# FFN down-projection: partial sums leave PSUM through ScalarE copies and are added into the residual by accumulating GpSimd DMAs

A Trainium2 kernel in raw Bass, reviewed for correctness before it was run.

## The reference

~~~python
import math
import jax, jax.numpy as jnp
from jax import lax
import numpy as np
D_MODEL = 2048
BATCH = 1
SEQ = 256
DEPTH = 2
CHUNK = 64
N_EVEN = (DEPTH + 1) // 2
N_ODD = DEPTH // 2
A_HEADS = 8
A_DK = 128
A_DV = 128
A_WIDTH = A_HEADS * A_DV
B_GROUPS = 8
B_GROUP_DIM = 128
B_WIDTH = B_GROUPS * B_GROUP_DIM
SGU_BLOCK = 128
AB_IN = 4 * A_WIDTH + 2 * B_WIDTH
AB_MIX = A_WIDTH + B_WIDTH
C_HEADS = 32
C_KV_HEADS = 4
C_GROUP = C_HEADS // C_KV_HEADS
HEAD_DIM = 64
WINDOW = 128
WINDOW_CHUNKS = WINDOW // CHUNK
KW = WINDOW_CHUNKS * CHUNK
QKV_DIM = (C_HEADS + 2 * C_KV_HEADS) * HEAD_DIM
ATTN_SCALE = HEAD_DIM ** -0.5
NUM_BUCKETS = 32
MAX_DISTANCE = 128
D_FF = -(-8 * D_MODEL // (3 * 256)) * 256
EPS = 1e-6
kernel_name = "hybrid_hgrn2_sgu_swa_sink_trunk"
def rms_norm(x, w):
    xf = x.astype(jnp.float32)
    y = xf * lax.rsqrt(jnp.mean(xf * xf, axis=-1, keepdims=True) + EPS)
    return (y * w.astype(jnp.float32)).astype(x.dtype)
def hgrn2_lower_bounds(lb_raw):
    cs = jnp.cumsum(jax.nn.softmax(lb_raw.astype(jnp.float32), axis=0), axis=0)
    return cs - cs[0:1]
def hgrn2_scan(q_raw, f_raw, i_val, lb):
    f32 = jnp.float32
    b_, s_, _ = q_raw.shape
    n_c = s_ // CHUNK
    q = jax.nn.silu(q_raw.astype(f32))
    fr = f_raw.astype(f32)
    log_f = jnp.logaddexp(jnp.log(lb), jnp.log1p(-lb) + jax.nn.log_sigmoid(fr))
    k = (1.0 - lb) * jax.nn.sigmoid(-fr)
    def to_chunks(t, d):
        return t.reshape(b_, n_c, CHUNK, A_HEADS, d).transpose(1, 0, 2, 3, 4)
    qc = to_chunks(q, A_DK)
    kc = to_chunks(k, A_DK)
    gc = to_chunks(log_f, A_DK)
    vc = to_chunks(i_val.astype(f32), A_DV)
    causal = jnp.tril(jnp.ones((CHUNK, CHUNK), dtype=bool))
    def step(state, inp):
        q_t, k_t, g_t, v_t = inp
        G = jnp.cumsum(g_t, axis=1)
        o_inter = jnp.einsum('blhk,bhkv->blhv', q_t * jnp.exp(G), state)
        diff = G[:, :, None] - G[:, None, :]
        decay = jnp.exp(jnp.where(causal[None, :, :, None, None], diff, -jnp.inf))
        att = jnp.einsum('bthk,bshk,btshk->bhts', q_t, k_t, decay)
        o_intra = jnp.einsum('bhts,bshv->bthv', att, v_t)
        G_last = G[:, -1]
        k_dec = k_t * jnp.exp(G_last[:, None] - G)
        new_state = jnp.exp(G_last)[..., None] * state + jnp.einsum('bshk,bshv->bhkv', k_dec, v_t)
        return new_state, o_inter + o_intra
    s0 = jnp.zeros((b_, A_HEADS, A_DK, A_DV), f32)
    _, o = lax.scan(step, s0, (qc, kc, gc, vc))
    return o.transpose(1, 0, 2, 3, 4).reshape(b_, s_, A_HEADS, A_DV)
def spatial_gating(u_raw, v_raw, v_norm, sw, sb):
    b_, s_, _ = u_raw.shape
    n_b = s_ // SGU_BLOCK
    u = jax.nn.gelu(u_raw, approximate=False)
    v = rms_norm(jax.nn.gelu(v_raw, approximate=False), v_norm)
    v = v.reshape(b_, n_b, SGU_BLOCK, B_GROUPS, B_GROUP_DIM)
    pos_chunk = jnp.arange(SGU_BLOCK) // CHUNK
    mask = pos_chunk[None, :] <= pos_chunk[:, None]
    w = jnp.where(mask[None], sw, jnp.zeros_like(sw))
    mixed = jnp.einsum('gts,bnsgc->bntgc', w, v) + sb.T[:, :, None]
    return u * mixed.reshape(b_, s_, B_WIDTH)
def even_mixer(h, w_in, lb, a_out_norm, b_v_norm, sw, sb, w_out):
    b_, s_, _ = h.shape
    proj = h @ w_in
    q_raw, f_raw, i_val, gate, u_raw, v_raw = jnp.split(
        proj, [A_WIDTH, 2 * A_WIDTH, 3 * A_WIDTH, 4 * A_WIDTH, 4 * A_WIDTH + B_WIDTH], axis=-1)
    o_a = hgrn2_scan(q_raw, f_raw, i_val, lb)
    o_a = rms_norm(o_a, a_out_norm.reshape(A_HEADS, A_DV))
    gate = jax.nn.silu(gate.astype(jnp.float32)).reshape(b_, s_, A_HEADS, A_DV)
    o_a = (o_a * gate).reshape(b_, s_, A_WIDTH).astype(h.dtype)
    o_b = spatial_gating(u_raw, v_raw, b_v_norm, sw, sb)
    return jnp.concatenate([o_a, o_b], axis=-1) @ w_out
def t5_bucket(rel):
    nb = NUM_BUCKETS // 2
    max_exact = nb // 2
    base = jnp.where(rel > 0, nb, 0)
    n = jnp.abs(rel)
    nf = jnp.maximum(n, 1).astype(jnp.float32)
    large = max_exact + (jnp.log(nf / max_exact) / math.log(MAX_DISTANCE / max_exact)
                         * (nb - max_exact)).astype(jnp.int32)
    large = jnp.minimum(large, nb - 1)
    return base + jnp.where(n < max_exact, n, large)
def band_bias(rel_bias):
    q_off = jnp.arange(CHUNK)[:, None]
    k_off = jnp.arange(KW)[None, :]
    rel = k_off - (WINDOW_CHUNKS - 1) * CHUNK - q_off
    bias = rel_bias[t5_bucket(rel)]
    return bias.transpose(2, 0, 1).reshape(C_KV_HEADS, C_GROUP, CHUNK, KW).astype(jnp.float32)
def chunk_window(t):
    n_c = t.shape[1]
    pad = [(0, 0)] * t.ndim
    parts = []
    for w in range(WINDOW_CHUNKS - 1, -1, -1):
        pad[1] = (w, 0)
        parts.append(jnp.pad(t, pad)[:, :n_c])
    return jnp.concatenate(parts, axis=2)
def window_attention(h, w_qkv, sinks, rel_bias, w_out):
    f32 = jnp.float32
    b_, s_, _ = h.shape
    n_c = s_ // CHUNK
    qkv = h @ w_qkv
    q, k, v = jnp.split(qkv, [C_HEADS * HEAD_DIM, (C_HEADS + C_KV_HEADS) * HEAD_DIM], axis=-1)
    q = q.reshape(b_, n_c, CHUNK, C_KV_HEADS, C_GROUP, HEAD_DIM)
    k = chunk_window(k.reshape(b_, n_c, CHUNK, C_KV_HEADS, HEAD_DIM))
    v = chunk_window(v.reshape(b_, n_c, CHUNK, C_KV_HEADS, HEAD_DIM))
    logits = jnp.einsum('bnqhgd,bnkhd->bnhgqk', q, k, preferred_element_type=f32) * ATTN_SCALE
    logits = logits + band_bias(rel_bias)[None, None]
    key_chunk = jnp.arange(n_c)[:, None] - (WINDOW_CHUNKS - 1) + jnp.arange(KW)[None, :] // CHUNK
    valid = key_chunk >= 0
    logits = jnp.where(valid[None, :, None, None, None, :], logits, -jnp.inf)
    sink = sinks.astype(f32).reshape(C_KV_HEADS, C_GROUP)[None, None, :, :, None]
    m = jnp.maximum(jnp.max(logits, axis=-1), sink)
    p = jnp.exp(logits - m[..., None])
    denom = jnp.sum(p, axis=-1) + jnp.exp(sink - m)
    o = jnp.einsum('bnhgqk,bnkhd->bnhgqd', p, v.astype(f32)) / denom[..., None]
    o = o.transpose(0, 1, 4, 2, 3, 5).reshape(b_, s_, C_HEADS * HEAD_DIM)
    return o.astype(h.dtype) @ w_out
def swiglu(h, w_in, w_out):
    g, u = jnp.split(h @ w_in, 2, axis=-1)
    return (jax.nn.silu(g) * u) @ w_out
def setup_inputs(seed: int = 0) -> dict:
    key = jax.random.key(seed)
    ks = jax.random.split(key, 17)
    f32 = jnp.float32
    nrm = lambda k, shape, s: jax.random.normal(k, shape, f32) * s
    return {
        "x": nrm(ks[0], (BATCH, SEQ, D_MODEL), 1.0),
        "mix_norm": 1.0 + nrm(ks[1], (DEPTH, D_MODEL), 0.02),
        "ffn_norm": 1.0 + nrm(ks[2], (DEPTH, D_MODEL), 0.02),
        "final_norm": 1.0 + nrm(ks[3], (D_MODEL,), 0.02),
        "w_ab_in": nrm(ks[4], (N_EVEN, D_MODEL, AB_IN), D_MODEL ** -0.5),
        "a_lb_raw": nrm(ks[5], (N_EVEN, A_HEADS * A_DK), 1.0),
        "a_out_norm": 1.0 + nrm(ks[6], (N_EVEN, A_WIDTH), 0.02),
        "b_v_norm": 1.0 + nrm(ks[7], (N_EVEN, B_WIDTH), 0.02),
        "b_spatial_w": nrm(ks[8], (N_EVEN, B_GROUPS, SGU_BLOCK, SGU_BLOCK), SGU_BLOCK ** -0.5),
        "b_spatial_b": 1.0 + nrm(ks[9], (N_EVEN, B_GROUPS, SGU_BLOCK), 0.1),
        "w_ab_out": nrm(ks[10], (N_EVEN, AB_MIX, D_MODEL), AB_MIX ** -0.5),
        "w_qkv": nrm(ks[11], (N_ODD, D_MODEL, QKV_DIM), D_MODEL ** -0.5),
        "c_sinks": nrm(ks[12], (N_ODD, C_HEADS), 0.5),
        "w_c_out": nrm(ks[13], (N_ODD, C_HEADS * HEAD_DIM, D_MODEL), (C_HEADS * HEAD_DIM) ** -0.5),
        "rel_bias": nrm(ks[14], (NUM_BUCKETS, C_HEADS), 0.5),
        "w_ffn_in": nrm(ks[15], (DEPTH, D_MODEL, 2 * D_FF), D_MODEL ** -0.5),
        "w_ffn_out": nrm(ks[16], (DEPTH, D_FF, D_MODEL), D_FF ** -0.5),
    }
def reference(x, mix_norm, ffn_norm, final_norm, w_ab_in, a_lb_raw, a_out_norm, b_v_norm,
              b_spatial_w, b_spatial_b, w_ab_out, w_qkv, c_sinks, w_c_out, rel_bias,
              w_ffn_in, w_ffn_out):
    lower_bounds = hgrn2_lower_bounds(a_lb_raw)
    for layer in range(DEPTH):
        idx = layer // 2
        h = rms_norm(x, mix_norm[layer])
        if layer % 2 == 0:
            mix = even_mixer(h, w_ab_in[idx], lower_bounds[idx], a_out_norm[idx], b_v_norm[idx],
                             b_spatial_w[idx], b_spatial_b[idx], w_ab_out[idx])
        else:
            mix = window_attention(h, w_qkv[idx], c_sinks[idx], rel_bias, w_c_out[idx])
        x = x + mix
        x = x + swiglu(rms_norm(x, ffn_norm[layer]), w_ffn_in[layer], w_ffn_out[layer])
    return rms_norm(x, final_norm)
_drawn_inputs = setup_inputs
def setup_inputs(seed=0):
    import zlib
    import numpy as np
    out = dict(_drawn_inputs(seed))
    spreads = {}
    factors = {'mix_norm': 2.891,
     'ffn_norm': 8.621,
     'final_norm': 25.416,
     'a_out_norm': 18.354,
     'b_v_norm': 22.985,
     'c_sinks': 179.03,
     'b_spatial_b': 3.789,
     'rel_bias': 8.0}
    for name, (base, spread) in spreads.items():
        noise = np.random.default_rng([zlib.crc32(name.encode()), seed]).standard_normal(out[name].shape)
        drawn = base * np.exp(spread * noise) if base else spread * noise
        out[name] = __import__('jax').numpy.asarray(drawn.astype(out[name].dtype))
    for name, factor in factors.items():
        out[name] = (out[name] * factor).astype(out[name].dtype)
    return out
~~~

## The kernel before

This version passed the check below.

Parts that the change does not touch are left out, as marked.

~~~python
from contextlib import ExitStack
import concourse.bass as bass
import numpy as np
from concourse import mybir
F32 = mybir.dt.float32
F32R = mybir.dt.float32r
I32 = mybir.dt.int32
ALU = mybir.AluOpType
ACT = mybir.ActivationFunctionType
AX = mybir.AxisListType
P = 128
D = 2048
T = 256
NT = T // P
KT = D // P
W = 512
GROUPS = D // W
HEADS = 8
CHUNK = 64
D_FF = 5632
FB = D_FF // W
X_PAIRS = [3, 1, 2, 3]
ABO_PAIRS = [0, 1, 2, 3]
CO_PAIRS = [1, 0, 2, 3]
LATER = [(n, k) for n in (2, 3) for k in range(0, 16, 2)]
ABO_ORDER = [(0, 8), (0, 10), (0, 12), (0, 14), (1, 8), (1, 10), (1, 12), (1, 14),
             (0, 0), (0, 2), (0, 4), (0, 6), (1, 0), (1, 2), (1, 4), (1, 6)] + LATER
CO_ORDER = [(0, 0), (0, 2), (0, 4), (0, 6), (1, 0), (1, 2), (1, 4), (1, 6),
            (0, 8), (0, 10), (1, 8), (1, 10), (0, 12), (0, 14), (1, 12), (1, 14)] + LATER
COLS = [0, 32, 16, 48]
C_KV = 4
C_HEADS = 32
HD = 64
EPS = 1e-6
LOWEST = -3.0e38
RING = 8
RAWS = 4
AB_ROUNDS = 12
R_AB = 0
R_ABO = R_AB + AB_ROUNDS
R_F0 = R_ABO + GROUPS
FFN_ROUNDS = 3 * FB
R_QKV = R_F0 + FFN_ROUNDS
QKV_ROUNDS = 5
R_CO = R_QKV + QKV_ROUNDS
R_F1 = R_CO + GROUPS
AB_COLS = [1024, 1536, 0, 512, 2048, 2560, 5120, 5632, 4096, 4608, 3072, 3584]
F_R, Q_R, I_R, V_R, U_R, GATE_R = range(0, 12, 2)
QKV_COLS = [2048, 0, 512, 1024, 1536]
LEVELS = [1, 2, 4, 8, 16, 32, 64]
C_IDENT, C_CAUSAL, C_MASK = 0, 1, 2
N_CONST = 2 + len(LEVELS)
# ... lines 53 to 63 left out
def trunk(nc, x_in, final_norm, w_ab_in, a_lb_raw, b_v_norm, w_ab_out, w_qkv, c_sinks, w_c_out,
          rel_bias, w_ffn_in, w_ffn_out, cols_in, spatial_in, consts_in, onehot_in, out):
    ctx = ExitStack()
    with ctx:
# ... lines 68 to 74 left out
        def sem(name):
            return ctx.enter_context(nc.semaphore(name))
# ... lines 77 to 107 left out
        KB = 1024
        at_mix = scratch
        E = sb("E", [P, NT, 1024], at=at_mix)
        G = sb("G", [P, NT, 1024], at=at_mix + 8 * KB)
# ... lines 112 to 115 left out
        r1 = at_mix + 32 * KB
        lf = sb("lf", [P, NT, 1024], at=r1)
        kk = sb("kk", [P, NT, 1024], at=r1 + 8 * KB)
        att = sb("att", [P, 3, 1024], at=r1)
        swT = sb("swT", [P, HEADS, P], at=bias_at + 4 * KB)
        v_a = sb("v_a", [P, NT, 1024], at=r1 + 12 * KB)
        f_raw = sb("f_raw", [P, NT, 1024], at=r1 + 16 * KB)
        q_tok = sb("q_tok", [P, NT, 1024], at=r1 + 20 * KB)
        v_b = sb("v_b", [P, NT, 1024], at=r1 + 20 * KB)
        mixB_hi = sb("mixB_hi", [P, HEADS, T], F32R, at=bias_at)
        mixB_lo = sb("mixB_lo", [P, HEADS, T], F32R, at=r1 + 20 * KB)
        o_sq = sb("o_sq", [P, NT, 1024], at=at_mix + 8 * KB)
        u_b = sb("u_b", [P, NT, 1024], at=r1 + 28 * KB)
        gate = sb("gate", [P, NT, 1024], at=r1 + 36 * KB)
        end = r1 + 44 * KB
        hid = sb("hid", [P, NT, W], at=at_mix)
        hT = [(sb(f"h{n}T_hi", [P, 4, T], F32R, at=at), sb(f"h{n}T_lo", [P, 4, T], F32R, at=at + 4 * KB))
              for n, at in enumerate((at_mix + 4 * KB, at_mix + 20 * KB))]
        fnorm = sb("fnorm", [P, D], at=at_mix + 12 * KB)
        q_c = sb("q_c", [P, 2, NT, W], at=r1)
        qT_c = sb("qT_c", [P, 2, 4, 4, CHUNK], at=r1 + 8 * KB)
        k_c = sb("k_c", [P, NT, C_KV, 2, HD], at=r1 + 16 * KB)
        kT_c = sb("kT_c", [P, C_KV, T], at=r1 + 20 * KB)
        v_c = sb("v_c", [P, 3, C_KV * HD], at=r1 + 24 * KB)
        probs = sb("probs", [P, 4, 4, P], at=r1 + 28 * KB)
        pT = sb("pT", [P, 4, 4, P], at=r1 + 36 * KB)
        assert end <= nc.sbuf_usable_end, (end, nc.sbuf_usable_end)
        rel_dram = nc.dram_tensor("rel_dram", [C_HEADS, CHUNK, 192], F32, kind="Internal").ap()
        ps = ctx.enter_context(nc.psum_tensor("ps", [P, 8, W], F32))
        PAIR = [ps[:, 2 * i:2 * i + 2, :] for i in range(4)]
        SIDE = [PAIR[2], PAIR[3]]
        flat = [pair.rearrange("p b n -> p (b n)") for pair in PAIR]
        side = flat[2:]
        ident = consts[:, C_IDENT, :]
        landed = [sem(f"landed{i}") for i in range(RAWS)]
        hi_ready, lo_ready, chunk_used = sem("hi_ready"), sem("lo_ready"), sem("chunk_used")
        x_in_s = [sem(f"x_in{i}") for i in range(GROUPS + 1)]
        const_in, mask_in, cols_in_s, sw_in, relb_in, sink_in, bvn_in = (
            sem(n) for n in ("const_in", "mask_in", "cols_in", "sw_in", "relb_in", "sink_in", "bvn_in"))
# ... lines 155 to 164 left out
        ab_read = sem("ab_read")
        f_chain = sem("f_chain")
        f_step, lf_ready = sem("f_step"), sem("lf_ready")
        kdiff_ready, k_ready = sem("kdiff_ready"), sem("k_ready")
        item_done = sem("item_done")
        side_free = [sem("side_a_free"), sem("side_b_free")]
        att_clear = sem("att_clear")
        e_ready, exp_done, scaled = sem("e_ready"), sem("exp_done"), sem("scaled")
        v_squares, v_mean, v_root, v_normed = sem("v_squares"), sem("v_mean"), sem("v_root"), sem("v_normed")
        v_rs = sem("v_rs")
        ob_ready, o_squares, o_mean, o_root, o_rs, oa_ready = (
            sem(n) for n in ("ob_ready", "o_squares", "o_mean", "o_root", "o_rs", "oa_ready"))
        mh_ready, mixT_ready = sem("mh_ready"), sem("mixT_ready")
        silu_ready, hid_ready = sem("silu_ready"), sem("hid_ready")
        ht_done, hh_ready, hT_ready = sem("ht_done"), sem("hh_ready"), sem("hT_ready")
        qkv_read = sem("qkv_read")
        v_mid_in, sink_ready = sem("v_mid_in"), sem("sink_ready")
        c_done = sem("c_done")
        kT_ready, qTc_ready = sem("kT_ready"), sem("qTc_ready")
        logit_ready, top_step, top_ready = sem("logit_ready"), sem("top_step"), sem("top_ready")
        exp_ready, sinke_ready, den_step, probs_ready = (
            sem("exp_ready"), sem("sinke_ready"), sem("den_step"), sem("probs_ready"))
        pT_ready, ch_ready, cT_ready = sem("pT_ready"), sem("ch_ready"), sem("cT_ready")
        fnorm_in, weighted, last_tile, y_dve, y_act, stored = (
            sem(n) for n in ("fnorm_in", "weighted", "last_tile", "y_dve", "y_act", "stored"))
        block = ctx.enter_context(nc.Block())
        @block.sync
        def _(sp):
            ab_w = w_ab_in[0].rearrange("(k p) n -> p k n", p=P)
            abo_w = w_ab_out[0].rearrange("(k p) n -> p k n", p=P)
            qkv_w = w_qkv[0].rearrange("(k p) n -> p k n", p=P)
            co_w = w_c_out[0].rearrange("(k p) n -> p k n", p=P)
            def load(r, s, view, k0, col):
                if not (isinstance(r, int) and r == 0 and s < RAWS):
                    sp.wait_ge(lo_ready, r * RING + (s + 1 - RAWS))
                sp.dma_start(raw[:, s % RAWS, :].rearrange("p (k n) -> p k n", k=2),
                             view[:, bass.ds(k0, 2), bass.ds(col, W)]).then_inc(landed[s % RAWS], 16)
            def load_round(r, view, col, first=0):
                for s in range(first, RING):
                    load(r, s, view, 2 * s, col)
# ... lines 205 to 223 left out
            def load_ffn(layer, base):
# ... lines 225 to 241 left out
                with sp.Fori(2, FB + 1) as m:
                    load_round(m * 3 + (base - 4), w1, (m - 1) * W)
                    load_round(m * 3 + (base - 3), w1, m * W + (D_FF - W))
                    down(m * 3 + (base - 2), m - 2)
                down(base + FFN_ROUNDS - 1, FB - 1)
            load_ffn(0, R_F0)
            for r in range(QKV_ROUNDS):
                load_round(R_QKV + r, qkv_w, QKV_COLS[r])
            load_output(R_CO, co_w, CO_ORDER)
            load_ffn(1, R_F1)
            ov = out[0].rearrange("(t p) d -> p t d", p=P)
            for t in range(NT):
                for n, (g, ready) in enumerate(((3, y_dve), (0, y_act), (2, y_dve), (1, y_act))):
                    sp.wait_ge(ready, 2 * t + n // 2 + 1)
                    sp.dma_start(ov[:, t, g * W:(g + 1) * W], x[:, t, g * W:(g + 1) * W]).then_inc(stored, 16)
            sp.wait_ge(stored, 16 * GROUPS * NT)
        @block.gpsimd
        def _(pool):
            pool.memset(ones[:, :], 1.0).then_inc(ones_set, 1)
            pool.wait_ge(ones_set, 1)
            pool.memset(swT[CHUNK:P, :, 0:CHUNK], 0.0).then_inc(swT_zeroed, 1)
        @block.scalar
        def _(act):
            def hi(r, s):
                act.wait_ge(landed[s % RAWS], r * (16 * RING // RAWS) + 16 * (s // RAWS + 1))
                if not (isinstance(r, int) and r == 0):
                    act.wait_ge(chunk_used, r * RING + (s + 1 - RING))
                act.activation(w_hi[:, s, :], raw[:, s % RAWS, :], ACT.Copy).then_inc(hi_ready, 1)
            def his(r, first, last):
                for s in range(first, last):
                    hi(r, s)
            done = [0]
            def ahead(r, s):
                for c in range(done[0], r * RING + s + 1):
                    hi(c // RING, c % RING)
                    done[0] = c + 1
            def xT_his(phase, g, banks):
                for b in range(2):
# ... lines 280 to 317 left out
            def read_round(r, fn, dst, c0):
                act.wait_ge(chunk_used, RING * (r + 1))
                for t in range(NT):
                    ins = act.activation(dst[:, t, c0:c0 + W], PAIR[r % 2][:, t, :], fn,
# ... lines 322 to 330 left out
            for r in range(1, AB_ROUNDS):
                if r == 5:
                    ahead(5, 1)
                    for t in range(NT):
                        act.wait_ge(item_done, 5 + t)
                        act.copy(qT[:, t, :], side[t]).then_inc(side_free[t], 1)
                ahead(r, 5)
                if r == 1:
# ... lines 339 to 363 left out
                if r == 3:
                    for t in range(NT):
                        act.wait_ge(item_done, t + 1)
                        act.copy(G[:, t, :], side[t]).then_inc(side_free[t], 1)
                if r >= 5:
                    for t in range(NT):
# ... lines 370 to 385 left out
            R = R_ABO
# ... lines 387 to 394 left out
            act.wait_ge(item_done, 27)
            act.copy(att[:, 2, :], side[0]).then_inc(side_free[0], 1)
            for t in range(NT):
                act.wait_ge(item_done, 28 + t)
                act.activation(o_sq[:, t, :], side[(1 + t) % 2], ACT.Square).then_inc(o_squares, 1)
                ahead(R + 1, 2 * t)
                act.wait_ge(o_mean, t + 1)
# ... lines 402 to 407 left out
                    ahead(r, s)
                    xT_his(phase, n, PAIR[pairs[n]])
                    square_group(phase, n)
            output_rounds(R_ABO, 1, ABO_PAIRS)
            def silu(f, layer, base):
                act.wait_ge(chunk_used, RING * (base + 1) if isinstance(f, int) and f == 0 else f * (3 * RING) + RING * base)
                for t in range(NT):
                    act.activation(hid[:, t, :], PAIR[0][:, t, :], ACT.Silu,
                                   scale=rstd[:, 2 * layer + 1, t:t + 1]).then_inc(silu_ready, 1)
            def hT_his(f, layer, hT_hi):
                for b in range(2):
                    act.wait_ge(ht_done, f * 2 + (2 * FB * layer + b + 1))
                    for h in range(2):
                        ins = act.copy(hT_hi[:, 2 * b + h, :], PAIR[1][:, b, h * T:(h + 1) * T])
                    ins.then_inc(hh_ready, 1)
            def ffn(layer, base):
                root(2 * layer + 1)
                act.wait_ge(rstd_ready, 2 * layer + 2)
                ahead(base + 1, 5)
                silu(0, layer, base)
                ahead(base + 2, 5)
                def block(f):
                    r = f * 3 + (base - 1)
                    his(r, 6, 8)
                    his(r + 1, 0, 1)
                    hT_his(f - 1, layer, hT[0][0])
                    his(r + 1, 1, 6)
                    silu(f, layer, base)
                    his(r + 1, 6, 8)
                    his(r + 2, 0, 8)
                    his(r + 3, 0, 4)
                with act.Fori(1, FB - 1) as f:
                    block(f)
                    his(f * 3 + (base + 2), 4, 6)
                block(FB - 1)
                hT_his(FB - 1, layer, hT[1][0])
                done[0] = (base + FFN_ROUNDS - 1) * RING + 4
                ahead(base + FFN_ROUNDS - 1, 5)
            ffn(0, R_F0)
            Q = R_QKV
            for g, (r, s, pair) in enumerate(((Q, 1, 0), (Q, 3, 1), (Q, 5, 2), (Q + 1, 0, 3))):
                ahead(r, s)
                xT_his(2, g, PAIR[pair])
                square_group(2, g)
            ahead(Q + 1, 1)
            root(2)
            def read_kv():
                act.wait_ge(chunk_used, RING * (R_QKV + 1))
                for t in range(NT):
                    keys = PAIR[0][:, t, 0:C_KV * HD].rearrange("p (j d) -> p j d", j=C_KV)
                    for half in range(2):
                        act.mul(k_c[:, t, :, half, :], keys, rstd[:, 2, t:t + 1])
                    ins = act.mul(v_c[:, t, :], PAIR[0][:, t, C_KV * HD:W], rstd[:, 2, t:t + 1])
# ... lines 461 to 464 left out
            def read_q(j):
                act.wait_ge(chunk_used, RING * (R_QKV + j + 2))
                for t in range(NT):
                    ins = act.mul(q_c[:, j % 2, t, :], PAIR[(j + 1) % 2][:, t, :], rstd[:, 2, t:t + 1])
# ... lines 469 to 479 left out
            def read_pT(j):
                act.wait_ge(c_done, c_item(j, "pT"))
                act.copy(pT[:, 2:4, :, :].rearrange("p n h q -> p (n h q)"), side[1]).then_inc(pT_ready, 1)
            def cT_his(j):
                for b in range(2):
                    act.wait_ge(c_done, c_item(j, "o"))
                    act.copy(mixT_hi[:, 4 * j:4 * j + 4, b * P:(b + 1) * P].rearrange("p k (n q) -> p n k q", n=2),
                             SIDE[0][:, b, :].rearrange("p (n k q) -> p n k q", n=2, k=4)).then_inc(ch_ready, 1)
            def read_qT(j):
                act.wait_ge(c_done, c_item(j, "qT"))
                act.copy(qT_c[:, j % 2, :, :, :].rearrange("p n k q -> p k n q"),
                         side[1].rearrange("p (k n q) -> p k n q", k=4, n=4)).then_inc(qTc_ready, 1)
            ahead(Q + 1, 5)
            act.wait_ge(rstd_ready, 3)
            read_kv()
            for j in range(C_KV):
# ... lines 496 to 502 left out
                if j >= 1:
                    ahead(r + 1, 3 if j < C_KV - 1 else 2)
                    read_pT(j - 1)
                    ahead(r + 1, 5 if j < C_KV - 1 else 3)
                    cT_his(j - 1)
            ahead(R_CO + 1, 5)
            exps(3)
            ahead(R_CO + 2, 0)
            read_pT(3)
            ahead(R_CO + 2, 1)
            cT_his(3)
            output_rounds(R_CO, 3, CO_PAIRS)
            act.dma_start(fnorm[:, :], final_norm.rearrange("(a n) -> a n", a=1).broadcast_to([P, D])).then_inc(fnorm_in, 16)
            ffn(1, R_F1)
            ahead(R_F1 + FFN_ROUNDS - 1, 7)
            act.wait_ge(squares, 2 * GROUPS * 4)
            act.activation(junk[:, 0:8], ones[:, :], ACT.Sqrt).then_inc(sqrt_loaded, 1)
            act.wait_ge(sqrt_loaded, 1)
            for g in range(GROUPS - 1):
                act.wait_ge(x_added, x_count(3, FB, g))
                square_group(4, g)
            for t in range(NT):
                act.wait_ge(x_added, x_count(3, FB, GROUPS - 2) + t + 1)
                square(4, GROUPS - 1, t)
                act.wait_ge(mean_ready, 4 + t + 1)
                act.activation(rms[:, 4, t:t + 1], rms[:, 4, t:t + 1], ACT.Sqrt).then_inc(root_ready, 1)
                act.wait_ge(rstd_ready, 4 + t + 1)
                for g in range(2):
                    c = slice(g * W, (g + 1) * W)
                    act.wait_ge(weighted, g + 1)
                    act.mul(x[:, t, c], x[:, t, c], rstd[:, 4, t:t + 1]).then_inc(y_act, 1)
        @block.vector
        def _(dve):
            def lo(r, s):
                dve.wait_ge(hi_ready, r * RING + (s + 1))
                dve.tensor_tensor(w_lo[:, s, :], raw[:, s % RAWS, :], w_hi[:, s, :], ALU.subtract).then_inc(lo_ready, 1)
            def los(r, first, last):
                for s in range(first, last):
                    lo(r, s)
            done = [0]
            def ahead(r, s):
                for c in range(done[0], r * RING + s + 1):
# ... lines 545 to 556 left out
            def norm(phase):
                dve.wait_ge(squares, 2 * GROUPS * (phase + 1))
                dve.tensor_reduce(rms[:, phase, :], ssq[:, phase, :, :], AX.X, ALU.add).then_inc(f_chain, 1)
                f_count[0] += 1
                dve.wait_ge(f_chain, f_count[0])
                dve.tensor_scalar(rms[:, phase, :], rms[:, phase, :], 1.0 / D, EPS, ALU.mult, ALU.add).then_inc(mean_ready, 1)
                dve.wait_ge(root_ready, phase + 1)
                dve.reciprocal(rstd[:, phase, :], rms[:, phase, :]).then_inc(rstd_ready, 1)
# ... lines 565 to 600 left out
            def keep(item, t, mask):
                dve.wait_ge(item_done, item + 1)
                m = consts[:, mask:mask + 1, :].bitcast(I32).broadcast_to([P, HEADS, P])
                dve.copy_predicated(att[:, t, :].rearrange("p (h t) -> p h t", h=HEADS), m,
                                    side[t].rearrange("p (h t) -> p h t", h=HEADS)).then_inc(side_free[t], 1)
            for r in range(1, AB_ROUNDS):
                if r == 4:
                    ahead(4, 0)
                    for t in range(NT):
                        dve.wait_ge(item_done, 3 + t)
                        dve.tensor_copy(kT[:, t, :], side[t]).then_inc(side_free[t], 1)
                    dve.memset(att[:, 0:2, :], 0.0).then_inc(att_clear, 1)
                if r == 5:
# ... lines 614 to 633 left out
                if r == V_R + 2:
                    dve.wait_ge(v_squares, 1)
                    dve.tensor_scalar(v_rstd[:, :, :], v_sum[:, :, :], 1.0 / 1024, EPS, ALU.mult, ALU.add).then_inc(v_mean, 1)
                    dve.wait_ge(v_root, 1)
                    after(dve.reciprocal(v_sum[:, :, :], v_rstd[:, :, :]))
# ... lines 639 to 643 left out
            R = R_ABO
# ... lines 645 to 679 left out
            dve.tensor_tensor(e1[:, :, 1, :], g1[:, :, 1, :],
                              g1[:, :, 0, CHUNK - 1:CHUNK].broadcast_to([P, HEADS, CHUNK]), ALU.add).then_inc(e_ready, 1)
            dve.wait_ge(exp_done, 15)
            dve.tensor_tensor(E[:, 0, :], E[:, 0, :], kT[:, 0, :], ALU.mult).then_inc(scaled, 1)
# ... lines 684 to 686 left out
            for t in range(NT):
                dve.wait_ge(o_squares, t + 1)
                after(dve.tensor_reduce(o_sum[:, t, :], o_sq[:, t, :].rearrange("p (h d) -> p h d", h=HEADS), AX.X, ALU.add))
                dve.tensor_scalar(o_rstd[:, t, :], o_sum[:, t, :], 1.0 / P, EPS, ALU.mult, ALU.add).then_inc(o_mean, 1)
                ahead(R + 1, 2 * t)
                dve.wait_ge(o_root, t + 1)
# ... lines 693 to 702 left out
            turned_los(3, 30, mixT_hi, mixT_lo, 4, lambda k: cols[:, 64 + k:65 + k])
            def add_group(n, banks):
                for t in range(NT):
                    ins = dve.tensor_tensor(x[:, t, n * W:(n + 1) * W], x[:, t, n * W:(n + 1) * W],
                                            banks[:, t, :], ALU.add)
                ins.then_inc(x_added, 1)
            def output_rounds(b, phase, pairs, order):
                ends = [max(c for c, (m, _) in enumerate(order) if m == n) for n in range(GROUPS)]
                def add(n):
                    dve.wait_ge(chunk_used, RING * b + ends[n] + 1)
                    add_group(n, PAIR[pairs[n]])
                def turned(n):
# ... lines 715 to 732 left out
            def hidden(f, layer, base):
                dve.wait_ge(chunk_used, RING * (base + 2) if isinstance(f, int) and f == 0 else f * (3 * RING) + RING * (base + 1))
                for t in range(NT):
                    dve.wait_ge(silu_ready, f * 2 + (2 * FB * layer + t + 1))
                    dve.scalar_tensor_tensor(out=hid[:, t, :], in0=PAIR[1][:, t, :],
                                             scalar=rstd[:, 2 * layer + 1, t:t + 1], in1=hid[:, t, :],
                                             op0=ALU.mult, op1=ALU.mult).then_inc(hid_ready, 1)
            def hT_los(f, layer, hT_hi, hT_lo):
                for b in range(2):
                    dve.wait_ge(hh_ready, f * 2 + (2 * FB * layer + b + 1))
                    for h in range(2):
                        ins = dve.tensor_tensor(hT_lo[:, 2 * b + h, :], PAIR[1][:, b, h * T:(h + 1) * T],
                                                hT_hi[:, 2 * b + h, :], ALU.subtract)
                    ins.then_inc(hT_ready, 1)
            def ffn(layer, base):
# ... lines 748 to 750 left out
                def block(f, last):
                    r = f * 3 + (base - 1)
                    los(r, 6, 8)
                    los(r + 1, 0, 1)
                    hT_los(f - 1, layer, *hT[0])
                    los(r + 1, 1, 8)
                    los(r + 2, 0, 6)
                    hidden(f, layer, base)
                    for n in range(GROUPS):
                        if n == 0:
                            los(r + 2, 6, 8)
                        elif n < GROUPS - 1 or not last:
                            los(r + 3, 2 * n - 2, 2 * n)
                        else:
                            hT_los(f, layer, *hT[1])
                            los(r + 3, 4, 6)
                        dve.wait_ge(chunk_used, r * RING + (2 * RING + 2 * n + 2))
                        add_group(n, SIDE[n % 2])
                with dve.Fori(1, FB - 1) as f:
                    block(f, False)
                block(FB - 1, True)
                done[0] = (base + FFN_ROUNDS - 1) * RING + 6
            ffn(0, R_F0)
            Y, Q = R_QKV - 1, R_QKV
            def add_last(n, r):
                dve.wait_ge(chunk_used, r * RING + 2 * n + 2)
                add_group(n, SIDE[n % 2])
            ahead(Y, 7)
            add_last(0, Y)
            ahead(Q, 1)
            xT_los(2, 0, PAIR[0])
            add_last(1, Y)
            ahead(Q, 3)
            add_last(2, Y)
            xT_los(2, 1, PAIR[1])
            ahead(Q, 5)
            add_last(3, Y)
            xT_los(2, 2, PAIR[2])
            ahead(Q + 1, 0)
            xT_los(2, 3, PAIR[3])
            ahead(Q + 1, 1)
# ... lines 792 to 846 left out
            dve.wait_ge(c_done, c_item(0, "kT"))
            dve.tensor_copy(kT_c[:, :, :].rearrange("p j t -> p (j t)"), side[0]).then_inc(kT_ready, 1)
            for j in range(C_KV):
                r = Q + 2 + j
# ... lines 851 to 876 left out
            for g in range(GROUPS - 1):
# ... lines 878 to 880 left out
                for t in range(NT):
                    dve.wait_ge(squares, 2 * (4 * GROUPS + g) + t + 1)
                    ins = dve.tensor_tensor(x[:, t, c], x[:, t, c], fnorm[:, c], ALU.mult)
                ins.then_inc(weighted, 1)
            def add_tile(t):
                c = slice((GROUPS - 1) * W, D)
                dve.wait_ge(last_tile, t + 1)
                dve.tensor_tensor(x[:, t, c], x[:, t, c], SIDE[1][:, t, :], ALU.add).then_inc(x_added, 1)
            def norm_tile(t):
                dve.wait_ge(squares, 2 * GROUPS * 5 - 1 + t)
                after(dve.tensor_reduce(rms[:, 4, t:t + 1], ssq[:, 4, t:t + 1, :], AX.X, ALU.add))
                dve.tensor_scalar(rms[:, 4, t:t + 1], rms[:, 4, t:t + 1], 1.0 / D, EPS, ALU.mult, ALU.add).then_inc(mean_ready, 1)
                dve.wait_ge(root_ready, 4 + t + 1)
                dve.reciprocal(rstd[:, 4, t:t + 1], rms[:, 4, t:t + 1]).then_inc(rstd_ready, 1)
# ... lines 895 to 909 left out
        def _(pe):
            def chunk(r, s, a_hi, a_lo, banks, k0, first, last):
                pe.wait_ge(lo_ready, r * RING + (s + 1))
                for h in range(2):
                    for t in range(NT):
                        ts = slice(t * P, (t + 1) * P)
                        for i, (a, w) in enumerate(((a_hi, w_hi), (a_hi, w_lo), (a_lo, w_hi))):
                            ins = pe.matmul(banks[:, t, :], a[:, k0 + h, ts], w[:, s, h * W:(h + 1) * W],
                                            start=first and h == 0 and i == 0, stop=last and h == 1 and i == 2)
                ins.then_inc(chunk_used, 1)
            def chunks(r, first, last, a_hi, a_lo, banks):
                for s in range(first, last):
                    chunk(r, s, a_hi, a_lo, banks, 2 * s, s == 0, s == RING - 1)
            def fresh_round(r, base, between):
                for s in range(RING):
                    pe.wait_ge(xT_ready, base + s + 1)
                    chunks(r, s, s + 1, xT_hi, xT_lo, PAIR[0])
                    if s in between:
                        between[s]()
            def turn_x(phase, g, banks, added):
                if added:
                    pe.wait_ge(x_added, added)
                for b in range(2):
                    if phase == 0 and g == 0:
# ... lines 934 to 948 left out
            def early():
                pe.wait_ge(relb_in, 32)
                pe.wait_ge(xT_ready, 8)
                pe.matmul(ps[0:32, 4, 0:191], relb[:, :], onehot[:, 0:191], start=True, stop=True).then_inc(relv_done, 1)
            fresh_round(0, 0, {0: turning_first(1), 2: turning_first(2), 4: turning_first(3), 7: early})
            chunks(1, 0, 8, xT_hi, xT_lo, PAIR[1])
# ... lines 955 to 970 left out
            X = (xT_hi, xT_lo)
# ... lines 972 to 1031 left out
            for t in range(NT):
# ... lines 1033 to 1037 left out
                ins.then_inc(item_done, 1)
            def output_chunks(base, order, pairs, first, last):
                for c in range(first, last):
                    n, k0 = order[c]
                    mine = [i for i, (m, _) in enumerate(order) if m == n]
                    hi_part, lo_part, k = (mixB_hi, mixB_lo, k0 - 8) if base == R_ABO and k0 >= 8 else (mixT_hi, mixT_lo, k0)
                    chunk(base + c // RING, c % RING, hi_part, lo_part, PAIR[pairs[n]], k, c == mine[0], c == mine[-1])
            def abo(first, last):
                output_chunks(R_ABO, ABO_ORDER, ABO_PAIRS, first, last)
            def turning(phase, n, pairs):
# ... lines 1048 to 1081 left out
            turn_mix(29, gate, 0)
            abo(7, 8)
            turn_mix(30, gate, 1)
            for s in range(8, 16):
                pe.wait_ge(mixT_ready, 4 + s % 4 + 1)
                abo(s, s + 1)
            later_groups(R_ABO, 1, ABO_PAIRS, ABO_ORDER)
            def turn_hidden(f, layer):
                pe.wait_ge(hid_ready, f * 2 + (2 * FB * layer + 2))
                for b in range(2):
                    for h in range(2):
                        for t in range(NT):
                            c = (2 * b + h) * P
                            ins = pe.transpose(PAIR[1][:, b, h * T + t * P:h * T + (t + 1) * P], hid[:, t, c:c + P], ident)
                    ins.then_inc(ht_done, 1)
            def down(r, f, layer, first, last, hT_hi, hT_lo):
                phase = 2 * layer + 1
                for s in range(first, last):
                    n = s // 2
                    if s == 0:
                        pe.wait_ge(hT_ready, f * 2 + (2 * FB * layer + 2))
                    if s % 2 == 0:
                        pe.wait_ge(x_added, f * 4 + (x_count(phase, 0, 3) + n - 1))
                    chunk(r, s, hT_hi, hT_lo, SIDE[n % 2], s % 2 * 2, s % 2 == 0, s % 2 == 1)
            def ffn(layer, base, between):
                phase = 2 * layer + 1
                pe.wait_ge(xT_ready, 8 * phase + 4)
                fresh_round(base, 8 * phase, between)
                chunks(base + 1, 0, 8, *X, PAIR[1])
                def block(f, last):
                    r = f * 3 + (base - 1)
                    pe.wait_ge(silu_ready, f * 2 + 2 * FB * layer)
                    chunks(r, 0, 3, *X, PAIR[0])
                    turn_hidden(f - 1, layer)
                    chunks(r, 3, 8, *X, PAIR[0])
                    pe.wait_ge(hT_ready, f * 2 + 2 * FB * layer)
                    chunks(r + 1, 0, 8, *X, PAIR[1])
                    if last:
                        down(r + 2, f - 1, layer, 0, 6, *hT[0])
                        turn_hidden(f, layer)
                        down(r + 2, f - 1, layer, 6, 8, *hT[0])
                    else:
                        down(r + 2, f - 1, layer, 0, 8, *hT[0])
                with pe.Fori(1, FB - 1) as f:
                    block(f, False)
                block(FB - 1, True)
            ffn(0, R_F0, {1: turning(1, 3, ABO_PAIRS)})
            Y, Q = R_QKV - 1, R_QKV
            down(Y, FB - 1, 0, 0, 4, *hT[1])
            turn_x(2, 0, PAIR[0], x_count(1, FB, 0))
            down(Y, FB - 1, 0, 4, 6, *hT[1])
            turn_x(2, 1, PAIR[1], x_count(1, FB, 1))
            down(Y, FB - 1, 0, 6, 8, *hT[1])
            turn_x(2, 2, PAIR[2], x_count(1, FB, 2))
            pe.wait_ge(xT_ready, 16 + 2)
            fresh_round(Q, 16, {1: lambda: turn_x(2, 3, PAIR[3], x_count(1, FB, 3))})
            chunks(Q + 1, 0, 3, *X, PAIR[1])
            pe.wait_ge(qkv_read, 1)
            for j in range(C_KV):
                for t in range(NT):
                    ins = pe.transpose(side[0][:, j * T + t * P:j * T + (t + 1) * P],
                                       k_c[:, t, j, :, :].rearrange("p a d -> p (a d)"), ident)
            ins.then_inc(c_done, 1)
            chunks(Q + 1, 3, 8, *X, PAIR[1])
            def turn_q(j):
                pe.wait_ge(qkv_read, j + 2)
                if j >= 1:
                    pe.wait_ge(logit_ready, 2 * j)
                for k in range(4):
                    for t in range(NT):
                        ins = pe.transpose(side[1][:, k * T + t * P:k * T + (t + 1) * P],
                                           q_c[:, j % 2, t, k * P:(k + 1) * P], ident)
                ins.then_inc(c_done, 1)
# ... lines 1155 to 1206 left out
            pe.wait_ge(qkv_read, 4)
            def co(first, last):
                output_chunks(R_CO, CO_ORDER, CO_PAIRS, first, last)
            pe.wait_ge(cT_ready, 4)
# ... lines 1211 to 1217 left out
            co(5, 6)
            query_key(3)
            co(6, 8)
            pe.wait_ge(cT_ready, 6)
            co(8, 10)
            turn_probs(3)
            co(10, 11)
            probs_values(3)
            co(11, 12)
            pe.wait_ge(cT_ready, 8)
            co(12, 16)
            later_groups(R_CO, 3, CO_PAIRS, CO_ORDER)
            ffn(1, R_F1, {1: turning(3, 3, CO_PAIRS)})
            r = R_F1 + FFN_ROUNDS - 1
            down(r, FB - 1, 1, 0, 6, *hT[1])
            pe.wait_ge(x_added, x_count(3, FB, 1))
            pe.wait_ge(lo_ready, RING * (r + 1))
            for t in range(NT):
                for k in range(4):
                    ts = slice(t * P, (t + 1) * P)
                    for i, (a, w) in enumerate(((hT[1][0], w_hi), (hT[1][0], w_lo), (hT[1][1], w_hi))):
                        ins = pe.matmul(SIDE[1][:, t, :], a[:, k, ts], w[:, RING - 2 + k // 2, k % 2 * W:(k % 2 + 1) * W],
                                        start=k == 0 and i == 0, stop=k == 3 and i == 2)
                ins.then_inc(last_tile, 1)
def x_count(phase, blocks, g):
    return phase // 2 * (GROUPS * (FB + 1)) + GROUPS * blocks + g + 1
def c_item(j, step):
    if step == "kT":
        return 1
    order = []
    for i in range(C_KV):
        order.append((i, "qT"))
        if i:
            order += [(i - 1, "pT"), (i - 1, "o")]
        order.append((i, "logits"))
    order += [(C_KV - 1, "pT"), (C_KV - 1, "o")]
    return 2 + order.index((j, step))
NAMES = ["x", "final_norm", "w_ab_in", "a_lb_raw", "b_v_norm", "w_ab_out", "w_qkv", "c_sinks",
         "w_c_out", "rel_bias", "w_ffn_in", "w_ffn_out"]
VECTORS = ["mix_norm", "ffn_norm", "a_out_norm", "b_spatial_b"]
def kernel(**inputs):
    import concourse.bacc as bacc
    from concourse.bass_utils import run_bass_kernel_spmd
    nc = bacc.Bacc("TRN2", target_bir_lowering=False, num_devices=1, dynamic_dma_scratch_size=1024)
# ... lines 1262 to 1267 left out
    args = [nc.dram_tensor(n, a.shape, F32, kind="ExternalInput").ap() for n, a in arrays.items()]
    out = nc.dram_tensor("out", (1, T, D), F32, kind="ExternalOutput").ap()
# ... lines 1270 to 1273 left out
~~~

## The change

VectorE no longer adds every FFN block's down-projection into `x`. For the first `FB - 1` blocks of each layer, ScalarE copies each group's PSUM pair into one of two `y` staging buffers, and a GpSimd DMA with `accum_op=ALU.add` adds it to the residual. The last block's sums are still added by VectorE, so that the following norm can start promptly. PSUM reuse is now gated on `y_copied`, staging reuse on one `y_landed` semaphore per buffer, and `x_count` shrinks to the adds VectorE still makes.

~~~diff
--- before.py
+++ after.py
@@ -131,8 +131,9 @@
         hid = sb("hid", [P, NT, W], at=at_mix)
         hT = [(sb(f"h{n}T_hi", [P, 4, T], F32R, at=at), sb(f"h{n}T_lo", [P, 4, T], F32R, at=at + 4 * KB))
               for n, at in enumerate((at_mix + 4 * KB, at_mix + 20 * KB))]
         fnorm = sb("fnorm", [P, D], at=at_mix + 12 * KB)
+        y = [sb(f"y{i}", [P, NT, W], at=r1 + 4 * KB * (1 + i)) for i in range(2)]
         q_c = sb("q_c", [P, 2, NT, W], at=r1)
         qT_c = sb("qT_c", [P, 2, 4, 4, CHUNK], at=r1 + 8 * KB)
         k_c = sb("k_c", [P, NT, C_KV, 2, HD], at=r1 + 16 * KB)
         kT_c = sb("kT_c", [P, C_KV, T], at=r1 + 20 * KB)
@@ -176,8 +177,9 @@
             sem(n) for n in ("ob_ready", "o_squares", "o_mean", "o_root", "o_rs", "oa_ready"))
         mh_ready, mixT_ready = sem("mh_ready"), sem("mixT_ready")
         silu_ready, hid_ready = sem("silu_ready"), sem("hid_ready")
         ht_done, hh_ready, hT_ready = sem("ht_done"), sem("hh_ready"), sem("hT_ready")
+        y_copied, y_landed = sem("y_copied"), [sem("y0_landed"), sem("y1_landed")]
         qkv_read = sem("qkv_read")
         v_mid_in, sink_ready = sem("v_mid_in"), sem("sink_ready")
         c_done = sem("c_done")
         kT_ready, qTc_ready = sem("kT_ready"), sem("qTc_ready")
@@ -259,8 +261,16 @@
         def _(pool):
             pool.memset(ones[:, :], 1.0).then_inc(ones_set, 1)
             pool.wait_ge(ones_set, 1)
             pool.memset(swT[CHUNK:P, :, 0:CHUNK], 0.0).then_inc(swT_zeroed, 1)
+            def add_y(layer, f, n):
+                pool.wait_ge(y_copied, (layer * (FB - 1) + f) * GROUPS + n + 1)
+                pool.dma_start(x[:, :, n * W:(n + 1) * W], y[n % 2][:, :, :],
+                               accum_op=ALU.add).then_inc(y_landed[n % 2], 16)
+            for layer in range(2):
+                for f in range(FB - 1):
+                    for n in range(GROUPS):
+                        add_y(layer, f, n)
         @block.scalar
         def _(act):
             def hi(r, s):
                 act.wait_ge(landed[s % RAWS], r * (16 * RING // RAWS) + 16 * (s // RAWS + 1))
@@ -419,31 +429,52 @@
                     act.wait_ge(ht_done, f * 2 + (2 * FB * layer + b + 1))
                     for h in range(2):
                         ins = act.copy(hT_hi[:, 2 * b + h, :], PAIR[1][:, b, h * T:(h + 1) * T])
                     ins.then_inc(hh_ready, 1)
+            def copy_y(f, layer, r, n):
+                if isinstance(f, int) and f == 0:
+                    if layer or n >= 2:
+                        act.wait_ge(y_landed[n % 2], 16 * (layer * (FB - 1) * 2 + n // 2))
+                else:
+                    act.wait_ge(y_landed[n % 2], f * 32 + 16 * (layer * (FB - 1) * 2 + n // 2))
+                act.wait_ge(chunk_used, r * RING + (2 * n + 2))
+                act.copy(y[n % 2][:, :, :].rearrange("p t w -> p (t w)"), side[n % 2]).then_inc(y_copied, 1)
             def ffn(layer, base):
                 root(2 * layer + 1)
                 act.wait_ge(rstd_ready, 2 * layer + 2)
                 ahead(base + 1, 5)
                 silu(0, layer, base)
-                ahead(base + 2, 5)
-                def block(f):
+                ahead(base + 2, 7)
+                def block(f, first):
                     r = f * 3 + (base - 1)
-                    his(r, 6, 8)
                     his(r + 1, 0, 1)
                     hT_his(f - 1, layer, hT[0][0])
                     his(r + 1, 1, 6)
                     silu(f, layer, base)
                     his(r + 1, 6, 8)
                     his(r + 2, 0, 8)
-                    his(r + 3, 0, 4)
-                with act.Fori(1, FB - 1) as f:
-                    block(f)
-                    his(f * 3 + (base + 2), 4, 6)
-                block(FB - 1)
+                    his(r + 3, 0, 2)
+                    copy_y(0 if first else f - 1, layer, r + 2, 0)
+                    his(r + 3, 2, 4)
+                    copy_y(0 if first else f - 1, layer, r + 2, 1)
+                def block_end(f, first):
+                    r = f * 3 + (base - 1)
+                    his(r + 3, 4, 6)
+                    copy_y(0 if first else f - 1, layer, r + 2, 2)
+                    his(r + 3, 6, 8)
+                    copy_y(0 if first else f - 1, layer, r + 2, 3)
+                block(1, True)
+                block_end(1, True)
+                with act.Fori(2, FB - 1) as f:
+                    block(f, False)
+                    block_end(f, False)
+                block(FB - 1, False)
+                r = base + FFN_ROUNDS - 2
+                copy_y(FB - 2, layer, r, 2)
                 hT_his(FB - 1, layer, hT[1][0])
-                done[0] = (base + FFN_ROUNDS - 1) * RING + 4
-                ahead(base + FFN_ROUNDS - 1, 5)
+                done[0] = (r + 1) * RING + 4
+                ahead(r + 1, 5)
+                copy_y(FB - 2, layer, r, 3)
             ffn(0, R_F0)
             Q = R_QKV
             for g, (r, s, pair) in enumerate(((Q, 1, 0), (Q, 3, 1), (Q, 5, 2), (Q + 1, 0, 3))):
                 ahead(r, s)
@@ -518,12 +549,12 @@
             act.wait_ge(squares, 2 * GROUPS * 4)
             act.activation(junk[:, 0:8], ones[:, :], ACT.Sqrt).then_inc(sqrt_loaded, 1)
             act.wait_ge(sqrt_loaded, 1)
             for g in range(GROUPS - 1):
-                act.wait_ge(x_added, x_count(3, FB, g))
+                act.wait_ge(x_added, x_count(3, 1, g))
                 square_group(4, g)
             for t in range(NT):
-                act.wait_ge(x_added, x_count(3, FB, GROUPS - 2) + t + 1)
+                act.wait_ge(x_added, x_count(3, 1, GROUPS - 2) + t + 1)
                 square(4, GROUPS - 1, t)
                 act.wait_ge(mean_ready, 4 + t + 1)
                 act.activation(rms[:, 4, t:t + 1], rms[:, 4, t:t + 1], ACT.Sqrt).then_inc(root_ready, 1)
                 act.wait_ge(rstd_ready, 4 + t + 1)
@@ -763,17 +794,17 @@
                             los(r + 3, 2 * n - 2, 2 * n)
                         else:
                             hT_los(f, layer, *hT[1])
                             los(r + 3, 4, 6)
-                        dve.wait_ge(chunk_used, r * RING + (2 * RING + 2 * n + 2))
-                        add_group(n, SIDE[n % 2])
                 with dve.Fori(1, FB - 1) as f:
                     block(f, False)
                 block(FB - 1, True)
                 done[0] = (base + FFN_ROUNDS - 1) * RING + 6
             ffn(0, R_F0)
             Y, Q = R_QKV - 1, R_QKV
             def add_last(n, r):
+                layer = 0 if r == Y else 1
+                dve.wait_ge(y_landed[n % 2], 16 * ((layer + 1) * (FB - 1) * 2 - 1 + n // 2))
                 dve.wait_ge(chunk_used, r * RING + 2 * n + 2)
                 add_group(n, SIDE[n % 2])
             ahead(Y, 7)
             add_last(0, Y)
@@ -1093,16 +1124,22 @@
                         for t in range(NT):
                             c = (2 * b + h) * P
                             ins = pe.transpose(PAIR[1][:, b, h * T + t * P:h * T + (t + 1) * P], hid[:, t, c:c + P], ident)
                     ins.then_inc(ht_done, 1)
+            def free_side(f, layer, n):
+                if n < 2 and isinstance(f, int) and f == 0:
+                    pe.wait_ge(x_added, x_count(2 * layer + 1, 0, 3))
+                elif isinstance(f, int) and f == FB - 1 and n >= 2:
+                    pe.wait_ge(x_added, x_count(2 * layer + 1, 1, n - 2))
+                else:
+                    pe.wait_ge(y_copied, f * 4 + (layer * (FB - 1) * 4 + n - 1))
             def down(r, f, layer, first, last, hT_hi, hT_lo):
-                phase = 2 * layer + 1
                 for s in range(first, last):
                     n = s // 2
                     if s == 0:
                         pe.wait_ge(hT_ready, f * 2 + (2 * FB * layer + 2))
                     if s % 2 == 0:
-                        pe.wait_ge(x_added, f * 4 + (x_count(phase, 0, 3) + n - 1))
+                        free_side(f, layer, n)
                     chunk(r, s, hT_hi, hT_lo, SIDE[n % 2], s % 2 * 2, s % 2 == 0, s % 2 == 1)
             def ffn(layer, base, between):
                 phase = 2 * layer + 1
                 pe.wait_ge(xT_ready, 8 * phase + 4)
@@ -1121,21 +1158,22 @@
                         turn_hidden(f, layer)
                         down(r + 2, f - 1, layer, 6, 8, *hT[0])
                     else:
                         down(r + 2, f - 1, layer, 0, 8, *hT[0])
-                with pe.Fori(1, FB - 1) as f:
+                block(1, False)
+                with pe.Fori(2, FB - 1) as f:
                     block(f, False)
                 block(FB - 1, True)
             ffn(0, R_F0, {1: turning(1, 3, ABO_PAIRS)})
             Y, Q = R_QKV - 1, R_QKV
             down(Y, FB - 1, 0, 0, 4, *hT[1])
-            turn_x(2, 0, PAIR[0], x_count(1, FB, 0))
+            turn_x(2, 0, PAIR[0], x_count(1, 1, 0))
             down(Y, FB - 1, 0, 4, 6, *hT[1])
-            turn_x(2, 1, PAIR[1], x_count(1, FB, 1))
+            turn_x(2, 1, PAIR[1], x_count(1, 1, 1))
             down(Y, FB - 1, 0, 6, 8, *hT[1])
-            turn_x(2, 2, PAIR[2], x_count(1, FB, 2))
+            turn_x(2, 2, PAIR[2], x_count(1, 1, 2))
             pe.wait_ge(xT_ready, 16 + 2)
-            fresh_round(Q, 16, {1: lambda: turn_x(2, 3, PAIR[3], x_count(1, FB, 3))})
+            fresh_round(Q, 16, {1: lambda: turn_x(2, 3, PAIR[3], x_count(1, 1, 3))})
             chunks(Q + 1, 0, 3, *X, PAIR[1])
             pe.wait_ge(qkv_read, 1)
             for j in range(C_KV):
                 for t in range(NT):
@@ -1229,9 +1267,9 @@
             later_groups(R_CO, 3, CO_PAIRS, CO_ORDER)
             ffn(1, R_F1, {1: turning(3, 3, CO_PAIRS)})
             r = R_F1 + FFN_ROUNDS - 1
             down(r, FB - 1, 1, 0, 6, *hT[1])
-            pe.wait_ge(x_added, x_count(3, FB, 1))
+            pe.wait_ge(x_added, x_count(3, 1, 1))
             pe.wait_ge(lo_ready, RING * (r + 1))
             for t in range(NT):
                 for k in range(4):
                     ts = slice(t * P, (t + 1) * P)
@@ -1239,9 +1277,9 @@
                         ins = pe.matmul(SIDE[1][:, t, :], a[:, k, ts], w[:, RING - 2 + k // 2, k % 2 * W:(k % 2 + 1) * W],
                                         start=k == 0 and i == 0, stop=k == 3 and i == 2)
                 ins.then_inc(last_tile, 1)
 def x_count(phase, blocks, g):
-    return phase // 2 * (GROUPS * (FB + 1)) + GROUPS * blocks + g + 1
+    return phase // 2 * (GROUPS * 2) + GROUPS * blocks + g + 1
 def c_item(j, step):
     if step == "kT":
         return 1
     order = []
~~~

## The check

The check is the build for the chip, then a run in the instruction-level simulator with its race detector on. The run must end, and the outputs must be finite and agree with the reference within bounds. The ways it can end:

A. it passes
B. a data race: two accesses to the same memory (SBUF, PSUM or DRAM) that nothing orders, a PSUM bank conflict among them
C. a semaphore race: a wait that different increments can meet, or an increment or clear that is not ordered with a wait and can change what the wait sees
D. deadlock or hang: instructions wait on each other for ever, whether the build finds the cycle, the simulator stops, or the run times out
E. NaN or inf turns up in an output or on the way
F. wrong values: finite, but they differ from the reference by more than the check allows
G. a read of memory that was never written or still holds another tile's data, or an access out of bounds
H. the build refuses the kernel: no space, an operand or instruction that the hardware rules do not allow, or a check of the builder such as low-precision accumulation
I. the chip stops the program with an error

## The review, before the run

**Increments of `y_copied`.** Per layer, `block(1)` and `block_end(1)` make 4 copies. The Fori over 2..9 makes 32, `block(10)` makes 2, and the tail makes 2. That is 40 = `(FB - 1) * GROUPS`, which matches Pool's `(layer * (FB - 1) + f) * GROUPS + n + 1`. Safe.

**Staging reuse.** Each `y` buffer feeds two DMAs per block. `copy_y` waits for 16 × the number of earlier DMAs from its buffer, `f * 32 + 16 * (layer * 20 + n // 2)`. At most one DMA per semaphore is therefore in flight, and no wait can be met by a mixture of increments. The same chain orders successive accumulates into one group of `x`: DMA (f,0) follows the landing of (f-1,2), which follows (f-1,0). Safe.

**PSUM.** `free_side` waits for `f*4 + layer*40 + n - 1` copies, exactly the copy of the pair's previous tenant. For block 0 with n < 2 it waits for `x_added` 4 or 12. For block 10 with n >= 2 it waits for the matching `add_last`. Safe.

**`x_added`.** Layer 0 gives 4 + 4, then w_c_out gives 4, so `x_count(3, 1, g)` = 13 + g. The final-tile wait is 14, after `add_last(1)`. Consistent.

**Lost VectorE waits.** The loop no longer waits on `chunk_used` after the down chunks. hT reuse is still ordered: `turn_hidden` follows the earlier `down` on PE, then `ht_done`, `hh_ready` and `hT_los`. `w_lo` reuse still goes through `hi_ready`.

**Overlays.** `y` lies at r1+4..12 KB, over `att`, `lf`/`kk`, `q_c[:, 1]` and half of `qT_c`. Earlier users are ordered through PE and `chunk_used`. Layer 0's DMAs are drained by `add_last` before the attention layer writes there. Safe.

**Deadlock.** ScalarE's copies 0 and 1 precede the his that need chunks 4 to 7. The tail takes copy 2, then `hT_his`, then copy 3, in the order PE produces them. No cycle found.

**Build.** `dynamic_dma_scratch_size=1024` is small, and Pool issued no DMA in the shown code before. Each transfer is 128 × 2 runs of 2 KB, about 17 write descriptors per engine. That probably fits.

**Draining the accumulates before VectorE touches `x`.** `add_last` waits for `16 * ((layer + 1) * 20 - 1 + n // 2)`: 19 or 20 landings in layer 0, 39 or 40 in layer 1. In layer 0 all four groups go through it, so group 3 waits for `y_landed[1]` = 320. That is right.

Layer 1 differs. The last group does not use `add_last`. It uses `add_tile`, which the change leaves alone:

`dve.wait_ge(last_tile, t + 1)`
`dve.tensor_tensor(x[:, t, c], x[:, t, c], SIDE[1][:, t, :], ALU.add)`

Here `c` is columns 1536..2047. The last accumulate into those columns is layer 1, f = 9, n = 3, which takes `y_landed[1]` from 624 to 640. The waits on `y_landed[1]` end at 624: `copy_y(9, 1, r, 3)` waits for 39 landings, and `add_last(1)` also waits for 39. `add_last(2)` waits for 640, but on `y_landed[0]`.

`last_tile` does not help. PE reaches it through `y_copied` 80, `x_added` 14 and `lo_ready`. These prove the staging copy is done, not that the DMA read and wrote `x`. The left-out lines predate `y_landed`, so they cannot wait on it.

So the DMA's read-modify-write of `x[:, :, 1536:2048]` and `add_tile`'s read and write of the same bytes have no order. The Trainium skill's "DMA: Bandwidth & Descriptors" page says an accumulate holds nothing between its read and its write, and that another access must wait for its semaphore. In time the DMA probably lands first, because most of a round of matmuls lies between, so values may look right. A detector that follows semaphores should still report it.

Least trust: `add_tile`, and any other path to `x` in layer 1 that bypasses `add_last`.

A 0.13, B 0.73, C 0.03, D 0.03, E 0.01, F 0.02, G 0.01, H 0.03, I 0.01

Forecast: B.

## The result

The version failed with a data race.

~~~text
RaceCondition: Single-core race (core 0)
READ(x_52) without proper synchronization with prior op WRITE(x_52) that updates y1_landed to 640, but this READ only waited on y1_landed >= 624. The prior op is SDMA packets on SWDGE queue 0 (qPoolDynamic) engines 0,1,2,3,4,5,6,7,8,9,10,11,12,13,14,15 (#79 on engine 0).
Prior Instruction I-1250 :  PL DMACopy wait:S[y_copied]>=80 out=[dt.float32@x_52_set+1536:[[4096, 128], [2048, 2], [1, 512]]] in=[dt.float32@y1_104_set:[[1024, 128], [512, 2], [1, 512]]] queue=qPoolDynamic mode=Copy oob_is_err=True cce_op=AluOpType.add single_packet=False ant_dge_precooked=False  update:S[y1_landed]+=16
Current Instruction I-4814 : DVE TensorTensor wait:S[last_tile]>=1 out=[dt.float32@x_52_set+1536:[[4096, 128], [1, 512]]] in=[dt.float32@x_52_set+1536:[[4096, 128], [1, 512]], dt.float32@ps_set+3072:[[4096, 128], [1, 512]]] op=AluOpType.add  update:S[x_added]++1
~~~

## The repair

A later version passed the same check. Against the failing version:

~~~diff
--- before.py
+++ after.py
@@ -925,18 +925,19 @@
                 dve.reciprocal(rstd[:, 4, t:t + 1], rms[:, 4, t:t + 1]).then_inc(rstd_ready, 1)
                 c = slice((GROUPS - 1) * W, D)
                 dve.wait_ge(rstd_ready, 4 + t + 1)
                 dve.scalar_tensor_tensor(out=x[:, t, c], in0=x[:, t, c], scalar=rstd[:, 4, t:t + 1], in1=fnorm[:, c],
                                          op0=ALU.mult, op1=ALU.mult).then_inc(y_dve, 1)
             def scale_group_2(t):
                 c = slice(2 * W, 3 * W)
                 dve.wait_ge(weighted, 3)
                 dve.tensor_scalar(x[:, t, c], x[:, t, c], rstd[:, 4, t:t + 1], None, ALU.mult).then_inc(y_dve, 1)
+            dve.wait_ge(y_landed[1], 16 * 2 * (FB - 1) * 2)
             add_tile(0)
             norm_tile(0)
             add_tile(1)
             scale_group_2(0)
             norm_tile(1)
             scale_group_2(1)
         @block.tensor
         def _(pe):
             def chunk(r, s, a_hi, a_lo, banks, k0, first, last):
~~~

## Why

**The fault.** The change moves most residual adds off VectorE and onto accumulating DMAs that Pool issues. Every later access to those columns of `x` must then be ordered after the matching `y_landed` count, directly or through another wait. One access was not given that order: `add_tile`, which finishes group 3 in layer 1.

`dve.wait_ge(last_tile, t + 1)`
`dve.tensor_tensor(x[:, t, c], x[:, t, c], SIDE[1][:, t, :], ALU.add)`

Here `c` is `slice((GROUPS - 1) * W, D)`, columns 1536 to 2047.

**The numbers.** Each block sends two DMAs from `y[1]`, for n = 1 and n = 3. With 10 blocks in each of 2 layers that makes 40 DMAs, so `y_landed[1]` ends at 640. Pool's last DMA is layer 1, f = 9, n = 3, with the wait `(1 * 10 + 9) * 4 + 3 + 1` = 80. This is the message's prior instruction: `wait:S[y_copied]>=80`, output `x_52_set+1536`, updating `y1_landed` to 640.

On the reader's side the highest known value is 624, which is 39 DMAs. `copy_y` for f = 9, n = 3 waits for `9 * 32 + 16 * (20 + 1)` = 624 before it refills `y[1]`. The formula in `add_last` also gives 624 for layer 1, n = 1. For n = 2 it gives 640, but on `y_landed[0]`. Group 3 of layer 1 does not pass through `add_last`.

`last_tile` does not close the gap. PE reaches it after `y_copied` has been 80, `x_added` 14 and `lo_ready` complete. The first shows that the staging copy was made and the second counts only VectorE's adds. Neither shows that the DMA has written `x`.

**Why it held before.** In the old version the same edge did carry the proof. PE waited for `x_count(3, FB, 1)` = 94, and VectorE's add of block 9, group 3 was number 92. Once that add became a DMA, `x_added` no longer counted it: PE's wait became 14 and stopped covering that write.

**The repair.** It adds one line before `add_tile(0)`:

`dve.wait_ge(y_landed[1], 16 * 2 * (FB - 1) * 2)`

The value is 16 × 2 × 10 × 2 = 640, the final count. The last DMA is issued only after the earlier 39 have landed, so 640 means that all 16 of its own increments have arrived. VectorE runs its queue in order, so the one wait covers both `add_tile(0)` and `add_tile(1)`. ScalarE's squares of this group wait on `x_added` from `add_tile`, so they inherit the order. This is a cure: it creates the missing order and does not merely quiet the detector. The other lines of that hunk are unchanged context, and the later version passed.

**What stays open.** The report names only the access with `last_tile` at 1, which is `add_tile(0)`. `add_tile(1)` reads bytes of the same DMA and was equally unordered by the code, but no separate report shows it. The message also does not say whether VectorE's 624 came from its own wait or through ScalarE and PE. Nor does the run tell whether the values would have been wrong.

## On a chip

It could do harm: if the DMA's write landed after VectorE's read, one of the two additions to those columns could be lost, leaving the output finite but wrong. The Trainium skill's "DMA: Bandwidth & Descriptors" page supports this, since an accumulating DMA reads its destination, writes it later and holds nothing in between. By the code PE runs about 60 matmuls between seeing `y_copied` at 80 and raising `last_tile` to 1, so the DMA may usually win; this was not run on a chip.

## The review in hindsight

The forecast was right in letter and in place. The deciding step was to ask which helper makes the last add into each group of `x` in each layer, and to see that "The last group does not use `add_last`. It uses `add_tile`, which the change leaves alone". The count then gave 640 for the last accumulate against waits that end at 624, the two numbers in the tool's message. It also asked what `last_tile` proves and found that it covers the staging copy but not the DMA's write.

One step was thin. The overlay paragraph says "Earlier users are ordered through PE and `chunk_used`" without a count for any of the buffers under `y`. The later version passed with the same overlays, so the check found no fault there.

The review could also have compared the old PE wait, 94, with the add it used to cover, 92. That shows why the unchanged `add_tile` was safe before and lost its order when that add left `x_added`.

## What to carry to other kernels

When writes to a buffer move from a compute engine to a DMA, list every later reader and writer of that buffer, unchanged code included, and find for each what orders it after the DMA, in most cases, as here, a wait on the DMA's own completion semaphore, direct or through a chain, and check that its value covers that DMA. Special-cased last tiles deserve the first look, because they can bypass the helper that received the new wait. A semaphore showing that the staging copy was made, or counting another engine's adds, does not by itself show that the DMA has landed. When a counter is renumbered, check which writes its old waits covered and whether the new values still cover them.
